# A change to a kernel

A Trainium2 kernel in raw Bass. Each change is traced through the code before it is run; then its result is given, and at the end why.

## The inputs

From the reference program:

~~~python
D_MODEL = 1024
BATCH = 1
SEQ = 512
DEPTH = 1
DEC_BATCH = 8
DEC_SEQ = 8
PAST_LEN = 1024
PAGE_SIZE = 128
SSM_WIDTH = D_MODEL // 2
SSM_GROUP = 16
SSM_GROUPS = SSM_WIDTH // SSM_GROUP
SSM_STATE = 64
N_HEADS = 8
N_KV_HEADS = 2
Q_PER_KV = N_HEADS // N_KV_HEADS
HEAD_DIM = 64
ATTN_WIDTH = N_HEADS * HEAD_DIM
KV_WIDTH = N_KV_HEADS * HEAD_DIM
WINDOW = 128
ROPE_DIM = HEAD_DIM // 4
ROPE_THETA = 500000.0
SPLITS = [SSM_WIDTH, SSM_WIDTH + ATTN_WIDTH, SSM_WIDTH + ATTN_WIDTH + KV_WIDTH,
          SSM_WIDTH + ATTN_WIDTH + 2 * KV_WIDTH, SSM_WIDTH + ATTN_WIDTH + 2 * KV_WIDTH + D_MODEL]
IN_WIDTH = SSM_WIDTH + ATTN_WIDTH + 2 * KV_WIDTH + 2 * D_MODEL
PEER_HEADS = 8
PEER_KEYS = 128
PEER_EXPERTS = PEER_KEYS * PEER_KEYS
PEER_KEY_DIM = 128
PEER_HALF = PEER_KEY_DIM // 2
PEER_TOPK = 16
PEER_BLOCK = 128
ALPHA = (2.0 * DEPTH) ** 0.25
BETA = (8.0 * DEPTH) ** -0.25
LN_EPS = 1e-5
NEG_INF = -1e30
kernel_name = "hybrid_s5_swa_peer_deepnorm_step"
~~~

The reference program's inputs, by name, type and shape:

~~~text
x_prompt: float32 [1, 512, 1024]
x_sample: float32 [8, 8, 1024]
cache_k_win: float32 [1, 8, 128, 2, 64]
cache_v_win: float32 [1, 8, 128, 2, 64]
state_ssm_re: float32 [1, 8, 32, 64]
state_ssm_im: float32 [1, 8, 32, 64]
w_in: float32 [1, 1024, 3328]
b_in: float32 [1, 3328]
ssm_a_re: float32 [1, 32, 64]
ssm_a_im: float32 [1, 32, 64]
ssm_log_dt: float32 [1, 32]
ssm_b_re: float32 [1, 32, 64, 16]
ssm_b_im: float32 [1, 32, 64, 16]
ssm_c_re: float32 [1, 32, 16, 64]
ssm_c_im: float32 [1, 32, 16, 64]
ssm_d: float32 [1, 512]
w_glu: float32 [1, 512, 2048]
b_glu: float32 [1, 2048]
attn_sinks: float32 [1, 8]
w_attn_up: float32 [1, 512, 1024]
w_out: float32 [1, 1024, 1024]
ln1_g: float32 [1, 1024]
ln1_b: float32 [1, 1024]
peer_wq: float32 [1, 1024, 1024]
peer_k1: float32 [1, 8, 128, 64]
peer_k2: float32 [1, 8, 128, 64]
peer_u: float32 [1, 16384, 1024]
peer_v: float32 [1, 16384, 1024]
ln2_g: float32 [1, 1024]
ln2_b: float32 [1, 1024]
~~~

## The kernel

This version passes the check below. Parts that the changes do not touch are left out, as marked.

~~~python
import math
from contextlib import ExitStack
import numpy as np
import concourse.bass as bass
from concourse import mybir
F32, U32 = mybir.dt.float32, mybir.dt.uint32
ALU, ACT = mybir.AluOpType, mybir.ActivationFunctionType
AX = mybir.AxisListType.X
DM, SEQ, NSEQ, STEP, PAST = 1024, 512, 8, 8, 1024
SSM, G, GC, NS = 512, 32, 16, 64
NH, NKV, HD, WIN, ROPE = 8, 2, 64, 128, 16
HP = NH // NKV
NE, KEYS, TOPK, HALF = 16384, 128, 16, 64
TOK = NSEQ * STEP + SEQ
CH = TOK // STEP
GP = G // 2
KT = DM // 128
ALPHA, EPS, NEG = 2.0 ** 0.25, 1e-5, -1e30
TILES = [(0, 64)] + [(64 + 128 * j, 128) for j in range(4)]
GROUPS = [[0, 1], [2, 3, 4]]
GC0 = [(0, 192), (192, 384)]
CHUNKS = [(0, 24), (24, 48)]
# ... lines 23 to 29 stand in the diff
          ("cc", 2 * GP * GC), ("k12", NH * KEYS), ("maskp", 2 * WIN), ("masks", 2 * (WIN + 64)),
          ("rope", 5 * ROPE), ("h0", 2 * GP * NSEQ), ("bu", 4), ("bgs", 8), ("bga", 8), ("bglu", 16),
          ("sinkp", NH), ("sinks", NKV), ("dskip", G * GC), ("iota", TOPK), ("bqkv", 768)]
SM, _c = {}, 0
for _n, _w in _SMALL:
    SM[_n] = (_c, _c + _w)
    _c += _w
SMC = _c
def n_slots(t):
    return 64 if t == 0 else 128
def schedule():
    s = [("tables",), ("u",), ("ut",), ("uc",), ("qkv", 0), ("qkv", 1), ("turn", 0), ("turn", 1), ("wt",), ("k",), ("ws",),
         ("rec", 0), ("ss",), ("gates", 0), ("gates", 1), ("pvs",), ("s", 0, 0), ("gates", 2), ("gates", 3), ("pv", 0, 0),
         ("s", 0, 1), ("gates", 4), ("gates", 5), ("pv", 0, 1), ("gates", 6), ("gates", 7), ("y", 0), ("ht", 0), ("rec", 1)]
    s += [("merge", 0, m) for m in range(8)]
    s += [("y", 1), ("ht", 1), ("wo", 0), ("wo", 1), ("xt", 0), ("xt", 1)] + [("wq", 0, h) for h in range(8)]
    s += [("sc", 1, 0), ("sc", 1, 1)] + [("top", 1, h) for h in range(8)] + [("choose", 1, i) for i in range(3)]
    tops = [[("sc", 0, 0), ("top", 0, 0)]] + [[("top", 0, h)] for h in (1, 2)] + [[("top", 0, 3), ("sc", 0, 1)]]
    tops += [[("top", 0, h)] for h in (4, 5, 6, 7)] + [[("choose", 0, 0)], [("choose", 0, 1)], [("choose", 0, 2), ("fold",)]]
    mix = [[("qkv", 2)], [("qkv", 3)], [("qkv", 4)], [("turn", 2), ("turn", 3), ("turn", 4), ("s", 1, 0)]]
    parts = [(j, kv) for j in range(1, 4) for kv in range(2)]
    for n, (j, kv) in enumerate(parts):
        mix.append([("pv", j, kv)] + ([("s", *parts[n + 1])] if n + 1 < len(parts) else []))
    for m in range(8):
        mix += [[("merge", 1, m)], []]
    mix += [[("wo", 2)], [("wo", 3), ("xt", 2)], [("wo", 4), ("xt", 3)], [("xt", 4), ("wq", 1, 0)]]
# ... lines 56 to 63 stand in the diff
        n = n_slots(t) // CHK
        nxt = [("sc", t + 1, 0), ("sc", t + 1, 1)] + [("top", t + 1, h) for h in range(8)] + [("choose", t + 1, i) for i in range(3)]
        for c in range(n):
            s.append(("peer", t, c))
            if c == 0 and t != ORDER[0]:
                s.append(("final", ORDER[ORDER.index(t) - 1]))
            if t in ORDER[:2]:
                at += per
                while b and at >= 1 - 1e-9:
                    s += b.pop(0)
                    at -= 1
            elif t < 4 and c >= 2 and c % 2 == 0 and nxt:
                s.append(nxt.pop(0))
        s.append(("last", t))
        if t == ORDER[1]:
            for x in b:
                s += x
    s.append(("final", ORDER[-1]))
    return s
def mixer_first(items):
    out, held = [], None
    for item in items:
        if item[0] in ("peer", "last") and held:
            out.append(held)
            held = None
        if item[0] == "peer":
            held = item
            out.append(("before", *item[1:]))
        else:
            out.append(item)
    return out + ([held] if held else [])
def item_jobs(item):
    k, a, ad = item[0], item[1:], "AD"
    if k == "u":
        return [(("u", c, m), "A", [("u", m)]) for c in range(2) for m in range(4)]
    if k in ("ut", "uc"):
        return [((k, i), "A", []) for i in range(8)]
    if k in ("wt", "k", "ws"):
        return [((k, i // 4, i % 4), ad[i % 2], []) for i in range(8)]
    if k == "y":
        return [(("y", a[0], i // 4, i % 4), "A", []) for i in range(8)]
    if k == "ht":
        return [(("ht", a[0], i // 2, i % 2), "A", []) for i in range(8)]
    if k == "qkv":
        g = a[0] > 1
        return [(("q", a[0]), "D", [(g, "q", i) for i in range(4)]), (("kv", a[0]), "D", [(g, "kv", i) for i in range(2)])]
    if k == "turn":
        return [(("qt", a[0]), "A", []), (("kt", a[0]), "A", [])]
    if k == "ss":
        return [(("ss", i // 2, i % 2), "D", []) for i in range(4)]
    if k == "pvs":
        return [(("spc",), "A", []), (("spn",), "A", []), (("so",), "D", [])]
    if k == "s":
        return [(("s", *a, hf), "D", []) for hf in range(2)]
    if k == "pv":
        return [(("pt", *a, i), "A", []) for i in range(2)] + [(("o", *a), "D", [])]
    if k == "gates":
        return [((w, 0, a[0]), "A", [(0, w, a[0])]) for w in ("gs", "ga")]
    if k == "merge":
        g, m = a
        jobs = [((w, g, m), "A", [(g, w, m)]) for w in ("gs", "ga")] if g else []
        return jobs + [(("gb", g, m), "A", [(g, "glu", m)]), (("gl", g, m), "D", [(g, "glu", m)]), (("up", g, m), "D", [(g, "up", m // 2)])]
    if k == "wo":
        return [(("wo", a[0], hf), "D", [(a[0] > 1, "wo", i) for i in range(8)]) for hf in range(2)]
    if k == "xt":
        return [(("xt", a[0], hf), "A", []) for hf in range(2)]
    if k == "wq":
        return [(("wq", *a), ad[a[1] % 2], [(a[0], "wq", a[1])])]
    if k == "sc":
        return [(("sc", a[0], side, a[1]), "S", []) for side in range(2)]
    if k == "last":
        return [(("po", a[0], hf), "D", []) for hf in range(2)]
    return []
class Plan:
    def __init__(self):
        self.items = schedule()
# ... lines 140 to 145 stand in the diff
            self.index[item] = kinds[item[0]]
            for key, who, pieces in item_jobs(item):
                if key[0] == "po":
                    bank = 6 + key[2]
                elif key[0] == "sc":
                    bank = key[2] + (4 if key[3] == 0 or key[1] == 0 else 6 if key[1] == 1 else 2)
                elif at < window:
                    bank, turn = turn % 8, turn + 1
                else:
                    bank, turn = turn % 4, turn + 1
                n += key[0] != "po"
                counts[who] += 1
                self.filled[key], self.drained[key], self.bank[key] = n, (who, counts[who]), bank
                self.before[key] = last.get(bank)
                last[bank] = (who, counts[who])
                for p in pieces:
                    p = (int(p[0]), *p[1:]) if len(p) == 3 else (0, *p)
# ... lines 163 to 169 stand in the diff
    piece_no = {p: i for i, p in enumerate(pieces)}
    ctx = ExitStack()
    with ctx:
        def sb(name, shape, dt=F32):
            return ctx.enter_context(nc.sbuf_tensor(name, shape, dt))
        def sem(name):
            return ctx.enter_context(nc.semaphore(name))
        wring = sb("wring", [128, RING, 1024])
        small = sb("small", [128, SMC])
        xT = sb("xT", [128, KT, TOK])
        hgT = sb("hgT", [128, 4, TOK])
        R = sb("region", [128, 31944])
        fin = sb("fin", [128, 2, GP, 1 + NSEQ])
        cx = sb("cx", [128, 10, 2, GP])
        stat = sb("stat", [128, 80])
        Bb = sb("Bbar", [128, 2, GP, GC])
        pw = sb("powers", [128, 2, GP, 9])
        a8 = sb("a8", [128, 2, 2, GP])
        def s(name, *dims):
            a, b = SM[name]
            v = small[:, a:b]
            if len(dims) == 2:
                v = v.rearrange("p (a b) -> p a b", a=dims[0])
            if len(dims) == 3:
                v = v.rearrange("p (a b c) -> p a b c", a=dims[0], b=dims[1])
            return v
        def view(at, *dims):
            v = R[:, at:at + math.prod(dims)]
            if len(dims) == 2:
                v = v.rearrange("p (a b) -> p a b", a=dims[0])
            if len(dims) == 3:
                v = v.rearrange("p (a b c) -> p a b c", a=dims[0], b=dims[1])
            if len(dims) == 4:
                v = v.rearrange("p (a b c d) -> p a b c d", a=dims[0], b=dims[1], c=dims[2])
            return v
        ident = s("ident")
        AB = view(0, 2, GP, STEP, GC)
        T1, T2 = view(4096, 8, 9, GC), view(4096 + 1152, 8, 9, GC)
        CA = view(6400, 2, GP, 9, GC)
        Wm = view(11008, 2, GP, 128)
        Tm = view(15104, G, 128)
        u_tok = view(19200, G, STEP, GC)
        y_tok = view(19200, STEP, G, GC)
        Kt = view(19200, G, STEP, GC)
        uT = view(23296, 4, TOK)
        U = view(25600, G, CH)
        H = view(27904, 2, GP, CH + 1)
        Wst = view(0, 2, GP, CH)
        eye_d, st1, st2 = view(5376, G, GC), view(5888, 2, GP, NSEQ), view(6144, 2, GP, NSEQ)
        early = hgT[:, :, :].rearrange("p a b -> p (a b)")
        zt = [early[:, 0:768]] + [view(a, 768) for a in (30240, 23936, 24704, 25472)]
        qs = early[:, 768:1024].rearrange("p (b n) -> p b n", b=NSEQ)
        qTg = [early[:, 1024:1536].rearrange("p (h n) -> p h n", h=4), view(26240, 4, 384)]
        oTg = [view(4352, 4, 192), view(26240, 4, 384)]
        kT, rt = view(31008, TOK), view(31584, 4, 10, 8)
        Pg, Psm = [view(2304, 4, 2 * WIN), view(27776, 4, 2 * WIN)], view(2304, 4, WIN + 64)
        PTg = [view(3328, 2, 4, 128), view(28800, 2, 4, 128)]
        kc, vc = view(23296, NSEQ, WIN), view(23296 + 1024, NSEQ, WIN)
        sg = view(11008, 2, 8, 192)
        gateg = [view(2304, 2, 1, 192), view(23936, 2, 3, 384)]
        partg = [view(2688, 2, 192), view(30848, 2, 384)]
        mTg = [view(23296, KT, 192), view(27776, KT, 384)]
        q2Tg = [view(26240, NH, 192), view(23936, NH, 384)]
        ln1, ln2 = view(13312, 2, DM), view(15360, 2, DM)
        x1 = view(8192, 5, DM)
        ring_u = [view(1024 * i, DM) for i in range(GR1)] + [wring[:, i, :] for i in range(6)]
        ring_v = [view(1024 * (GR1 + i), DM) for i in range(GR1)] + [wring[:, 6 + i, :] for i in range(2)] + \
                 [view(27008 + 1024 * i, DM) for i in range(4)]
        diag = view(17408, DR, 128)
        cand = view(18432, TOPK, TOPK)
        eq = view(18432, NH * TOPK // 2, TOPK)
        acc = view(19456, DM)
        scr = view(20480, 256)
        v16, i16f = view(20736, 2, NH, TOPK), view(20992, 2, NH, TOPK)
        top = view(21248, NH, TOPK)
        posf, ef = view(21376, 2, NH * TOPK), view(21632, 2, NH * TOPK)
        gts, gtf = view(21888, 2, 128), view(22144, 64)
        hdot, hact, aact = view(22208, 2, 128), view(22464, 2, 128), view(22720, 2, 128)
        i16 = view(22976, 2, NH, TOPK).bitcast(U32)
        pos = view(23232, NH, TOPK).bitcast(U32)
        pos2 = view(23360, 2, NH * TOPK).bitcast(U32)
        idx, idxf = view(23616, 2, 128).bitcast(U32), view(23872, 64).bitcast(U32)
        bank = [ctx.enter_context(nc.psum_tensor(f"bank{i}", [128, 512], F32)) for i in range(8)]
        filled = sem("bank_filled")
        drained = {"D": sem("bank_drained_by_vector"), "A": sem("bank_drained_by_scalar"), "S": sem("scores_read_by_vector")}
        w_here = [sem(f"weights_in_slot{i}") for i in range(RING)]
        small_in, xT_in, caches_in, x_in, ln_in = (sem(n) for n in ("small_in", "xT_in", "caches_in", "x_in", "ln_in"))
        xT2_in, x2_in, ln2_in = sem("xT2_in"), sem("x2_in"), sem("ln2_in")
        vstep, astep = sem("vector_step"), sem("scalar_step")
        tables_ready = sem("ssm_tables_ready")
        toep_zero = sem("toeplitz_zeroed")
        kernel_ready = sem("impulse_response_ready")
        toep_in = sem("toeplitz_placed")
        states_ready = sem("chunk_states_ready")
        roped = sem("rotary_done")
        scored = sem("scores_masked")
        expd_s = sem("exponentials_ready")
        probs = sem("probabilities_ready")
        sig = sem("gates_ready")
        merged = sem("merged_part_ready")
        var_s, std_s = sem("variance_ready"), sem("deviation_ready")
        x1_s = sem("x1_tile_ready")
        sc_s, sce_s = sem("top_scores_ready"), sem("top_exponentials_ready")
        idx_s = sem("expert_indices_ready")
        fold_in = sem("folded_sample_in")
        g_u = [sem(f"u_rows_in{i}") for i in range(GR2)]
        g_v = [sem(f"v_rows_in{i}") for i in range(GR2)]
        dots, v_used, v_used_d = sem("u_dot_done"), sem("v_rows_used"), sem("v_rows_used_by_vector")
        act_s, a_s, diag_s = sem("gelu_ready"), sem("activation_ready"), sem("diagonal_ready")
        y_s, y_out = sem("y_tile_ready"), sem("y_stored")
        kv_out, ssm_out, win_out = sem("kv_stored"), sem("ssm_stored"), sem("cached_window_stored")
        block = ctx.enter_context(nc.Block())
        def wait_item(eng, item):
            f, d, a, sc = plan.passed[item]
            eng.wait_ge(filled, f)
            eng.wait_ge(drained["D"], d)
            eng.wait_ge(drained["A"], a)
            if sc:
                eng.wait_ge(drained["S"], sc)
        def group(t):
            return int(t > 1)
        def rel(t):
            return TILES[t][0] - GC0[group(t)][0]
# ... lines 293 to 305 stand in the diff
            eng.wait_ge(v_used_d if on_dve[q] else v_used, by_dve[q] if on_dve[q] else by_pe[q])
        @block.sync
        def _(sp):
            xv = io["xT"].rearrange("(k p) n -> p k n", p=128)
            sp.dma_start(xT[:, :, 0:192], xv[:, :, 0:192]).then_inc(xT_in, 16)
            for i, p in enumerate(pieces):
                if i == 1:
                    sp.dma_start(xT[:, :, 192:TOK], xv[:, :, 192:TOK]).then_inc(xT2_in, 16)
                if i >= RING:
                    sp.wait_ge(filled, plan.filled[plan.last_use[pieces[i - RING]]])
                if p == (1, "wo", 0):
                    wait_item(sp, ("sc", 0, 1))
                    for t in GROUPS[1]:
                        t0, tn = TILES[t]
                        sp.dma_start(x1[0:tn, t, :], io["x"][t0:t0 + tn, :]).then_inc(x2_in, 16)
                sp.dma_start(wring[:, i % RING, :], io["w"][i]).then_inc(w_here[i % RING], 16)
        @block.gpsimd
        def _(pool):
            nc.gpsimd.memset(Tm[:, :, :], 0.0).then_inc(toep_zero, 1)
            for c, o in (("ckn", "kws"), ("cvn", "vws")):
                pool.dma_start(io[o][:, 0:WIN - STEP, :], io[c][:, STEP:WIN, :]).then_inc(win_out, 16)
            wait_item(pool, ("ut",))
            pool.dma_start(kc, io["kcT"]).then_inc(caches_in, 16)
            pool.dma_start(vc, io["vc"]).then_inc(caches_in, 16)
            pool.wait_ge(toep_zero, 1)
            pool.wait_ge(kernel_ready, 1)
            for i in range(STEP):
                pool.dma_start(Tm[16 * i:16 * i + 16, :, GC * i:128],
                               Kt.rearrange("p g j c -> p g (j c)")[0:16, :, 0:128 - GC * i]).then_inc(toep_in, 16)
            wait_item(pool, ("ht", 1))
            for t in GROUPS[0]:
                t0, tn = TILES[t]
                pool.dma_start(x1[0:tn, t, :], io["x"][t0:t0 + tn, :]).then_inc(x_in, 16)
            pool.dma_start(ln1, io["lnp"].rearrange("p (a b) -> p a b", a=4)[:, 0:2, :]).then_inc(ln_in, 16)
            pool.wait_ge(states_ready, 3)
            pool.dma_start(io["ssm"], fin[:, :, :, :].rearrange("p a b c -> p (a b c)")).then_inc(ssm_out, 16)
            pool.dma_start(ln2, io["lnp"].rearrange("p (a b) -> p a b", a=4)[:, 2:4, :]).then_inc(ln2_in, 16)
            for n, t in enumerate(ORDER):
                ns, base = n_slots(t), slot_base[t]
                pool.wait_ge(idx_s, n + 1)
                if t == 0:
                    pool.wait_ge(fold_in, 16 * 5)
                if t == 2:
                    wait_item(pool, ("wq", 1, 7))
                ind = idxf if t == 0 else idx[:, n % 2, :]
                def u_row(k):
                    q = base + k
                    if before[q] is not None:
                        pool.wait_ge(dots, before[q] + 1)
                    pool.indirect_dma_start(ring_u[place[q]], None, io["pu"],
                                            bass.IndirectOffsetOnAxis(ind[:, k:k + 1], 0)).then_inc(g_u[place[q]], 16)
                def v_row(k):
                    q = base + k
                    if before[q] is not None:
                        wait_v_used(pool, before[q])
                    pool.indirect_dma_start(ring_v[place[q]], None, io["pv"],
                                            bass.IndirectOffsetOnAxis(ind[:, k:k + 1], 0)).then_inc(g_v[place[q]], 16)
                for k in range(ns):
                    u_row(k)
                    if k >= CHK:
                        v_row(k - CHK)
                for k in range(ns - CHK, ns):
                    v_row(k)
        @block.tensor
        def _(pe):
            def enter(key):
                if plan.before[key]:
                    who, n = plan.before[key]
                    pe.wait_ge(drained[who], n)
# ... lines 375 to 383 left out
            def do_u():
                for c, (c0, cn) in enumerate(GC0):
# ... lines 386 to 539 left out
                last.then_inc(filled, 1)
            def rows_of(what, g, m):
                c0, cn = GC0[g]
                src, k0, kn = {"gs": (xT, 0, 8), "ga": (xT, 0, 8), "gb": (hgT, 4, 4), "gl": (hgT, 0, 4), "up": (oTg[g], 4 * (m % 2), 4)}[what]
                s0 = 0 if what == "up" else c0
                b = enter((what, g, m))
                w = (arrived(g, "up", m // 2) if what == "up" else arrived(g, "glu", m) if what in ("gb", "gl")
                     else arrived(g, what, m)).rearrange("p (k n) -> p k n", k=8)
                for k in range(kn):
                    last = mm(b[:, 0:cn], w[:, k0 + k, :], src[:, k, s0:s0 + cn], start=k == 0, stop=k == kn - 1)
                last.then_inc(filled, 1)
            def do_gates(m):
                rows_of("gs", 0, m)
                rows_of("ga", 0, m)
            def do_merge(g, m):
                if m == 0:
                    after(("o", 3 if g else 0, 1))
                    after(("ht", g, 3, 1))
                for what in (("gs", "ga") if g else ()) + ("gb", "gl", "up"):
                    rows_of(what, g, m)
            def do_wo(t):
                g, tn = group(t), TILES[t][1]
                after(("up", g, 7))
                for hf in range(2):
                    b = enter(("wo", t, hf))
                    for k in range(KT):
                        w = arrived(g, "wo", k)
                        last = mm(b[0:tn, :], mTg[g][:, k, rel(t):rel(t) + tn], w[:, 512 * hf:512 * hf + 512], start=k == 0, stop=k == KT - 1)
                    last.then_inc(filled, 1)
            def do_xt(t):
                tn = TILES[t][1]
                pe.wait_ge(x1_s, plan.index[("wo", t)])
                for hf in range(2):
                    b = enter(("xt", t, hf))
                    for i in range(4):
                        k = 4 * hf + i
                        last = tr(b[:, 128 * i:128 * i + tn], x1[0:tn, t, 128 * k:128 * k + 128], ident[0:tn, 0:tn])
                    last.then_inc(filled, 1)
            def do_wq(g, h):
                c0, cn = GC0[g]
                after(("xt", GROUPS[g][-1], 1))
                b = enter(("wq", g, h))
                w = arrived(g, "wq", h).rearrange("p (k n) -> p k n", k=8)
                for k in range(KT):
                    last = mm(b[:, 0:cn], w[:, k, :], xT[:, k, c0:c0 + cn], start=k == 0, stop=k == KT - 1)
                last.then_inc(filled, 1)
            def do_sc(t, i):
                g, tn = group(t), TILES[t][1]
                after(("wq", g, 6))
                after(("wq", g, 7))
                k12 = s("k12", NH, KEYS)
                for side in range(2):
                    rows = slice(64 * side, 64 * side + 64)
                    b = enter(("sc", t, side, i))
                    for h in range(4):
                        last = mm(b[0:tn, 128 * h:128 * h + 128], q2Tg[g][rows, 4 * i + h, rel(t):rel(t) + tn], k12[rows, 4 * i + h, :],
                                  start=True, stop=True)
                    last.then_inc(filled, 1)
            def weigh(t, c):
                tn, ns, base = TILES[t][1], n_slots(t), slot_base[t]
                for k in range(CHK * c, CHK * c + CHK):
                    q = base + k
                    if k == 0:
                        enter(("po", t, 0)), enter(("po", t, 1))
                    if on_dve[q]:
                        continue
                    d = q - by_dve[q]
                    pe.wait_ge(diag_s, d + 1)
# ... lines 608 to 614 stand in the diff
                    for hf in range(2):
                        last = mm(bank[6 + hf][0:tn, :], s("fold") if t == 0 else ident, acc[:, 512 * hf:512 * hf + 512],
                                  start=False, stop=True)
                    last.then_inc(v_used, 1)
            def do_peer(t, c):
                if c:
                    weigh(t, c - 1)
            def do_last(t):
                weigh(t, n_slots(t) // CHK - 1)
            here = {"u": do_u, "ut": do_ut, "uc": do_uc, "wt": do_wt, "k": do_k, "ws": do_ws, "y": do_y, "ht": do_ht, "qkv": do_qkv,
                    "turn": do_turn, "ss": do_ss, "pvs": do_pvs, "s": do_s, "pv": do_pv, "gates": do_gates, "merge": do_merge,
                    "wo": do_wo, "xt": do_xt, "wq": do_wq, "sc": do_sc, "peer": do_peer, "last": do_last}
            for item in mixer_first(plan.items):
                if item[0] in here:
                    here[item[0]](*item[1:])
        @block.vector
        def _(dve):
            V = nc.vector
            steps = [0]
            def step(ins):
                steps[0] += 1
                ins.then_inc(vstep, 1)
                dve.wait_ge(vstep, steps[0])
            def drain(key, ins):
                who, n = plan.drained[key]
                ins.then_inc(drained[who], 1)
                dve.wait_ge(drained[who], n)
            def full(key):
                dve.wait_ge(filled, plan.filled[key])
                return bank[plan.bank[key]]
            def cmul(out, x, y, t1, t2):
                n = x.shape[2]
                step(V.tensor_tensor(t1, x, y[:, 0:1, :].broadcast_to([128, 2, n]), ALU.mult))
                step(V.tensor_tensor(t2, x[:, 1::-1, :], y[:, 1:2, :].broadcast_to([128, 2, n]), ALU.mult))
                step(V.tensor_tensor(out[:, 0, :], t1[:, 0, :], t2[:, 0, :], ALU.subtract))
                step(V.tensor_tensor(out[:, 1, :], t1[:, 1, :], t2[:, 1, :], ALU.add))
            ta, tb, w, wk, T, E = (cx[:, i, :, :] for i in range(6))
            a_, num = cx[:, 6, :, :], cx[:, 8, :, :]
            def do_tables():
                dve.wait_ge(small_in, 16)
                dve.wait_ge(astep, 1)
                step(V.tensor_copy(a_[:, 0, :], s("are")))
                step(V.tensor_copy(a_[:, 1, :], s("aim")))
                step(V.scalar_tensor_tensor(out=w, in0=a_, scalar=1.0 / 256, in1=cx[:, 7, 0:1, :].broadcast_to([128, 2, GP]),
                                            op0=ALU.mult, op1=ALU.mult))
                step(V.tensor_scalar(T, w, 1.0 / 8, None, ALU.mult))
                step(V.tensor_scalar(T[:, 0, :], T[:, 0, :], 1.0, None, ALU.add))
                for k in range(7, 0, -1):
                    step(V.tensor_scalar(wk, w, 1.0 / k, None, ALU.mult))
                    cmul(T, wk, T, ta, tb)
                    if k > 1:
                        step(V.tensor_scalar(T[:, 0, :], T[:, 0, :], 1.0, None, ALU.add))
                step(V.tensor_copy(E, T))
                for _ in range(8):
                    step(V.tensor_copy(wk, E))
                    step(V.tensor_scalar(wk[:, 0, :], wk[:, 0, :], 2.0, None, ALU.add))
                    cmul(E, wk, E, ta, tb)
                step(V.tensor_tensor(ta, a_, a_, ALU.mult))
                step(V.tensor_tensor(tb[:, 0, :], ta[:, 0, :], ta[:, 1, :], ALU.add))
                step(V.reciprocal(tb[:, 1, :], tb[:, 0, :]))
                step(V.tensor_tensor(wk, a_, tb[:, 1:2, :].broadcast_to([128, 2, GP]), ALU.mult))
                step(V.tensor_scalar(wk[:, 1, :], wk[:, 1, :], -1.0, None, ALU.mult))
                cmul(num, E, wk, ta, tb)
                bb, cc = s("bb", 2, GP * GC).rearrange("p a (g c) -> p a g c", c=GC), s("cc", 2, GP * GC).rearrange("p a (g c) -> p a g c", c=GC)
                small1 = T1.rearrange("p a b c -> p (a b c)")[:, 0:256].rearrange("p (g c) -> p g c", c=GC)
                small2 = T2.rearrange("p a b c -> p (a b c)")[:, 0:256].rearrange("p (g c) -> p g c", c=GC)
                def over_c(x):
                    return x.unsqueeze(2).broadcast_to([128, GP, GC])
# ... lines 683 to 724 left out
            def do_k():
# ... lines 726 to 731 left out
                dve.wait_ge(drained["A"], plan.drained[("k", 1, 2)][1])
# ... lines 733 to 739 left out
            def do_rec(part):
                dve.wait_ge(drained["A"], plan.drained[("ws", 1, 2)][1])
# ... lines 742 to 829 left out
            def do_merge(g, m):
# ... lines 831 to 837 left out
                dve.wait_ge(drained["A"], plan.drained[("gb", g, m)][1])
# ... lines 839 to 870 left out
                    b = full(("wq", g, h))
                    drain(("wq", g, h), V.tensor_copy(q2Tg[g][:, h, :], b[:, 0:GC0[g][1]]))
            def top_keys(t, h):
                tn = TILES[t][1]
                for side in range(2):
                    b = full(("sc", t, side, h // 4))
                    sc = b[0:tn, 128 * (h % 4):128 * (h % 4) + 128]
                    va, vb = v16[0:tn, side, h, 0:8], v16[0:tn, side, h, 8:16]
                    ia, ib = i16[0:tn, side, h, 0:8], i16[0:tn, side, h, 8:16]
                    rest = scr[0:tn, 0:128]
                    step(V.max(out=va, in_=sc))
                    step(V.max_index(out=ia, in_max=va, in_values=sc))
                    ins = V.match_replace(out=rest, in_to_replace=va, in_values=sc, imm_value=-3.0e38)
                    drain(("sc", t, side, h // 4), ins) if h % 4 == 3 else step(ins)
                    step(V.max(out=vb, in_=rest))
                    step(V.max_index(out=ib, in_max=vb, in_values=rest))
                cd = cand[0:tn].rearrange("p a b -> p (a b)")
                step(V.tensor_tensor(cand[0:tn], v16[0:tn, 0, h, :].unsqueeze(2).broadcast_to([tn, TOPK, TOPK]),
                                     v16[0:tn, 1, h, :].unsqueeze(1).broadcast_to([tn, TOPK, TOPK]), ALU.add))
                rest = scr[0:tn, 0:256]
                step(V.max(out=top[0:tn, h, 0:8], in_=cd))
                step(V.max_index(out=pos[0:tn, h, 0:8], in_max=top[0:tn, h, 0:8], in_values=cd))
                step(V.match_replace(out=rest, in_to_replace=top[0:tn, h, 0:8], in_values=cd, imm_value=-3.0e38))
                step(V.max(out=top[0:tn, h, 8:16], in_=rest))
                step(V.max_index(out=pos[0:tn, h, 8:16], in_max=top[0:tn, h, 8:16], in_values=rest))
            def do_choose(t, part):
                n, tn = ORDER.index(t), TILES[t][1]
                gt = gts[0:tn, n % 2, :].rearrange("p (h k) -> p h k", h=NH)
                if part == 0:
                    V.tensor_tensor(gt, top[0:tn], top[0:tn, :, 0:1].broadcast_to([tn, NH, TOPK]), ALU.subtract).then_inc(sc_s, 1)
                    step(V.tensor_scalar(pos2[0:tn, 0, :], pos[0:tn].rearrange("p h k -> p (h k)"), 4, None, ALU.logical_shift_right))
                    step(V.tensor_scalar(pos2[0:tn, 1, :], pos[0:tn].rearrange("p h k -> p (h k)"), 15, None, ALU.bitwise_and))
                    step(V.tensor_copy(posf[0:tn], pos2[0:tn]))
                    step(V.tensor_copy(i16f[0:tn], i16[0:tn]))
                if part < 2:
                    for side in range(2):
                        half = slice(64 * part, 64 * part + 64)
                        heads = eq[0:tn].rearrange("p (h k) a -> p h k a", h=NH // 2)
                        step(V.tensor_tensor(eq[0:tn], posf[0:tn, side, half].unsqueeze(2).broadcast_to([tn, 64, TOPK]),
                                             s("iota")[0:tn].unsqueeze(1).broadcast_to([tn, 64, TOPK]), ALU.is_equal))
                        step(V.tensor_tensor(heads, heads, i16f[0:tn, side, 4 * part:4 * part + 4].unsqueeze(2).broadcast_to(
                                             [tn, NH // 2, TOPK, TOPK]), ALU.mult))
                        step(V.tensor_reduce(ef[0:tn, side, half], eq[0:tn], AX, ALU.add))
                    return
                step(V.scalar_tensor_tensor(out=ef[0:tn, 0, :], in0=ef[0:tn, 0, :], scalar=float(KEYS), in1=ef[0:tn, 1, :],
                                            op0=ALU.mult, op1=ALU.add))
                step(V.tensor_copy(idx[0:tn, n % 2, :], ef[0:tn, 0, :]))
                dve.wait_ge(sce_s, n + 1)
                sm, rs = stat[0:tn, 20:28], stat[0:tn, 28:36]
                step(V.tensor_reduce(sm, gt, AX, ALU.add))
                step(V.reciprocal(rs, sm))
                V.tensor_tensor(gt, gt, rs.unsqueeze(2).broadcast_to([tn, NH, TOPK]), ALU.mult).then_inc(idx_s, 1)
                dve.wait_ge(idx_s, n + 1)
            def do_top(t, h):
                if (t, h) == (ORDER[0], 0):
                    wait_item(dve, ("ht", 1))
                top_keys(t, h)
            done = [0]
            def gated(t, c):
                n = ORDER.index(t)
                gt = gtf if t == 0 else gts[:, n % 2, :]
                done[0] += 1
                dve.wait_ge(act_s, done[0])
                k = slice(CHK * c, CHK * c + CHK)
                V.tensor_tensor(aact[:, n % 2, k], hact[:, n % 2, k], gt[:, k], ALU.mult).then_inc(a_s, 1)
            def add_row(t, k):
                n, q = ORDER.index(t), slot_base[t] + k
                if not on_dve[q]:
# ... lines 939 to 945 stand in the diff
                else:
                    dve.wait_ge(v_used_d, by_dve[q] - 1)
                    V.scalar_tensor_tensor(out=acc, in0=ring_v[place[q]], scalar=aact[:, n % 2, k:k + 1], in1=acc,
                                           op0=ALU.mult, op1=ALU.add).then_inc(v_used_d, 1)
            def do_peer(t, c):
                n, base = ORDER.index(t), slot_base[t]
                if t == 0 and c == 0:
                    dve.wait_ge(fold_in, 16 * 5)
                for k in range(CHK * c, CHK * c + CHK):
                    q = base + k
                    dve.wait_ge(g_u[place[q]], 16 * nth[q])
                    V.tensor_tensor_reduce(out=ring_u[place[q]], in0=ring_u[place[q]], in1=x1[:, t, :], scale=1.0, scalar=0.0,
                                           op0=ALU.mult, op1=ALU.add, accum_out=hdot[:, n % 2, k:k + 1]).then_inc(dots, 1)
                    if c:
                        if k == CHK * c:
                            gated(t, c - 1)
                        add_row(t, k - CHK)
            def do_last(t):
                gated(t, n_slots(t) // CHK - 1)
                for k in range(n_slots(t) - CHK, n_slots(t)):
                    add_row(t, k)
            def do_final(t):
                tn = TILES[t][1]
                dve.wait_ge(v_used, by_pe[slot_base[t] + n_slots(t) - 1] + (t < 2))
                dve.wait_ge(ln2_in, 16)
                for hf in range(2):
                    half = slice(512 * hf, 512 * hf + 512)
                    drain(("po", t, hf), V.scalar_tensor_tensor(out=x1[0:tn, t, half], in0=x1[0:tn, t, half], scalar=ALPHA,
                                                                in1=bank[6 + hf][0:tn, :], op0=ALU.mult, op1=ALU.add))
                layer_norm(x1[0:tn, t, :], x1[0:tn, t, :], tn, ln2).then_inc(y_s, 1)
            here = {"tables": do_tables, "wt": do_wt, "k": do_k, "ws": do_ws, "rec": do_rec, "qkv": do_qkv, "ss": do_ss, "pvs": do_pvs,
                    "s": do_s, "pv": do_pv, "merge": do_merge, "wo": do_wo, "wq": do_wq, "top": do_top, "choose": do_choose,
                    "peer": do_peer, "last": do_last, "final": do_final}
            for item in plan.items:
                if item[0] in here:
                    here[item[0]](*item[1:])
        @block.scalar
        def _(act):
            S = nc.scalar
            steps = [0]
            def step(ins):
                steps[0] += 1
                ins.then_inc(astep, 1)
                act.wait_ge(astep, steps[0])
            def drain(key, ins):
                who, n = plan.drained[key]
                ins.then_inc(drained["A"], 1)
                act.wait_ge(drained["A"], n)
            def full(key):
                act.wait_ge(filled, plan.filled[key])
                return bank[plan.bank[key]]
            def copy(out, in_):
                return S.activation(out, in_, ACT.Copy)
            def do_tables():
                act.dma_start(small[:, :], io["small"]).then_inc(small_in, 16)
                act.wait_ge(small_in, 16)
                step(S.activation(cx[:, 7, 0, :], s("ldt"), ACT.Exp))
            def do_u():
                for c, (c0, cn) in enumerate(GC0):
                    for m in range(4):
                        b = full(("u", c, m))
                        drain(("u", c, m), S.activation(uT[:, m, c0:c0 + cn], b[:, 0:cn], ACT.Identity, bias=s("bu")[:, m:m + 1]))
            def do_ut():
                for i in range(8):
                    b = full(("ut", i))
                    drain(("ut", i), copy(u_tok[0:CH, :, i, :], b[0:CH, :].rearrange("p (g c) -> p g c", c=GC)))
            def do_uc():
                for i in range(8):
                    b = full(("uc", i))
# ... lines 1015 to 1031 left out
            def do_y(part):
# ... lines 1033 to 1037 left out
                for par in range(2):
                    for i in range(4):
                        b = full(("y", part, par, i))
                        drain(("y", part, par, i), S.activation(y_tok[0:cn, :, 8 * i + par:8 * i + par + 7:2, :].rearrange("p j g c -> p g j c"),
# ... lines 1042 to 1072 left out
            def exponentials(n, scores, width):
                act.wait_ge(scored, n)
                step(S.activation(stat[:, 8:8 + width], stat[:, 8:8 + width], ACT.Exp))
                S.activation(scores, scores, ACT.Exp).then_inc(expd_s, 1)
# ... lines 1077 to 1092 left out
            def do_gates(m):
                if m == 0:
                    wait_item(act, ("ws",))
                for i, what in enumerate(("gs", "ga")):
                    b = full((what, 0, m))
                    drain((what, 0, m), S.activation(sg[:, i, m], b[:, 0:192], ACT.Sigmoid, bias=s("b" + what)[:, m:m + 1]))
            def do_merge(g, m):
# ... lines 1100 to 1105 left out
                if m >= 2:
                    act.wait_ge(drained["D"], plan.drained[("up", g, m - 2)][1])
                for i, what in enumerate((("gs", "ga") if g else ()) + ("gb",)):
                    bias = s("bglu")[:, 8 + m:9 + m] if what == "gb" else s("b" + what)[:, m:m + 1]
                    b = full((what, g, m))
                    drain((what, g, m), S.activation(gt[:, i], b[:, 0:cn], ACT.Sigmoid, bias=bias))
            norms = [0]
            def deviation(tn):
                norms[0] += 1
                act.wait_ge(var_s, norms[0])
                S.activation(stat[0:tn, 79:80], stat[0:tn, 78:79], ACT.Sqrt).then_inc(std_s, 1)
# ... lines 1117 to 1129 left out
            def do_choose(t, part):
# ... lines 1131 to 1134 left out
                S.activation(gts[0:tn, n % 2, :], gts[0:tn, n % 2, :], ACT.Exp).then_inc(sce_s, 1)
# ... lines 1136 to 1145 left out
            def diagonals(t, c):
                n, tn, base = ORDER.index(t), TILES[t][1], slot_base[t]
# ... lines 1148 to 1150 left out
                for k in range(CHK * c, CHK * c + CHK):
                    q = base + k
                    if on_dve[q]:
# ... lines 1154 to 1157 left out
                    diag_slot.append(q)
                    S.activation(diag[:, d % DR, 0:tn], eye, ACT.Copy, scale=aact[:, n % 2, k:k + 1]).then_inc(diag_s, 1)
            def do_peer(t, c):
                n, base = ORDER.index(t), slot_base[t]
                act.wait_ge(dots, base + CHK * c + CHK)
                k = slice(CHK * c, CHK * c + CHK)
                S.activation(hact[:, n % 2, k], hdot[:, n % 2, k], ACT.Gelu).then_inc(act_s, 1)
# ... lines 1165 to 1167 left out
            def do_last(t):
                diagonals(t, n_slots(t) // CHK - 1)
# ... lines 1170 to 1178 left out
            for item in mixer_first(plan.items):
                if item[0] in here:
                    here[item[0]](*item[1:])
# ... lines 1182 to 1185 left out
def packed_inputs(I):
# ... lines 1187 to 1213 left out
    for t, (t0, tn) in enumerate(TILES):
# ... lines 1215 to 1268 left out
~~~

## The check

Each version is built for the chip and then run in the instruction-level simulator with its race detector on. The run must end, and the outputs must be finite and agree with the reference within bounds. A version can fail by a data race, a semaphore race, a deadlock, NaN or inf, wrong values, a read of memory that it has not written, or a refusal by the build. The simulator fills memory that was never written with NaN and refuses most reads of bytes that still belong to an earlier tile.

## Change 1, to the kernel above

~~~diff
--- before.py
+++ after.py
@@ -23,7 +23,7 @@
 ORDER = [1, 0, 2, 3, 4]
 RING = 8
 GR1, GR2 = 4, 10
-V_SHARE = (1, 4, 7)
+V_SHARE = {1: [2] * 7 + [5] * 9, 0: [5] * 2 + [3] * 4 + [1] * 2}
 DR = 8
 CHK = 4
 _SMALL = [("ident", 128), ("fold", 64), ("are", GP), ("aim", GP), ("ldt", GP), ("bb", 2 * GP * GC),
@@ -56,8 +56,11 @@
     mix += [[("wq", 1, h)] for h in range(1, 8)]
     mix += [[("sc", 2, 0), ("sc", 2, 1), ("top", 2, 0)]] + [[("top", 2, h)] for h in range(1, 8)] + [[("choose", 2, i)] for i in range(3)]
     b = []
-    while mix:
-        b += ([tops.pop(0)] if tops else []) + [mix.pop(0)]
+    for n, entry in enumerate(mix):
+        if tops and (n < 4 or not entry):
+            b.append(tops.pop(0))
+        if entry:
+            b.append(entry)
     steps = [("peer", t, c) for t in ORDER[:2] for c in range(n_slots(t) // CHK)]
     per, at = len(b) / len(steps), 0.0
     for t in ORDER:
@@ -140,6 +143,7 @@
         self.filled, self.drained, self.before, self.bank = {}, {}, {}, {}
         self.passed, self.index, self.pieces, self.last_use = {}, {}, [], {}
         window = self.items.index(("peer", ORDER[0], 0))
+        scores_read = 0
         last, n, counts, turn, kinds = {}, 0, {"D": 0, "A": 0, "S": 0}, 0, {}
         for at, item in enumerate(self.items):
             kinds[item[0]] = kinds.get(item[0], 0) + 1
@@ -163,7 +167,9 @@
                     if p not in self.last_use:
                         self.pieces.append(p)
                     self.last_use[p] = key
-            self.passed[item] = (n, counts["D"], counts["A"], counts["S"])
+            if item[0] == "top" and item[2] % 4 == 3:
+                scores_read += 2
+            self.passed[item] = (n, counts["D"], counts["A"], scores_read)
 def hybrid_step(nc, io):
     plan = Plan()
     pieces = plan.pieces
@@ -293,13 +299,14 @@
         slot_base, place, nth, before, by_pe, by_dve, on_dve = {}, [], [], [], [], [], []
         for t in ORDER:
             slot_base[t] = len(place)
+            share = V_SHARE.get(t, [0] * (n_slots(t) // 8))
             for k in range(n_slots(t)):
                 q = len(place)
                 place.append(q % GR1 if t < 2 else (q - slot_base[2]) % GR2)
                 earlier = [i for i in range(max(0, q - 2 * GR2), q) if place[i] == place[q]]
                 before.append(earlier[-1] if earlier else None)
                 nth.append(nth[earlier[-1]] + 1 if earlier else 1)
-                on_dve.append(t < 2 and k % 8 in V_SHARE)
+                on_dve.append((k % 8 + 1) * share[k // 8] // 8 > k % 8 * share[k // 8] // 8)
                 by_dve.append(sum(on_dve))
                 by_pe.append(q + 1 - by_dve[q] + min(len(slot_base) - 1, 2))
         def wait_v_used(eng, q):
@@ -608,7 +615,7 @@
                     pe.wait_ge(g_v[place[q]], 16 * nth[q])
                     for hf in range(2):
                         last = mm(bank[6 + hf][0:tn, :], diag[:, d % DR, 0:tn], ring_v[place[q]][:, 512 * hf:512 * hf + 512],
-                                  start=k == 0, stop=t > 1 and k == ns - 1)
+                                  start=k == 0, stop=t not in V_SHARE and k == ns - 1)
                     last.then_inc(v_used, 1)
                 if c == ns // CHK - 1 and t < 2:
                     pe.wait_ge(v_used_d, by_dve[base + ns - 1])
@@ -939,7 +946,7 @@
                     return
                 dve.wait_ge(a_s, done[0])
                 dve.wait_ge(g_v[place[q]], 16 * nth[q])
-                if k == V_SHARE[0]:
+                if not any(on_dve[slot_base[t]:q]):
                     if n:
                         dve.wait_ge(v_used, by_pe[slot_base[t] - 1] + 1)
                     V.tensor_scalar(acc, ring_v[place[q]], aact[:, n % 2, k:k + 1], None, ALU.mult).then_inc(v_used_d, 1)
~~~

### Trace

1. The hunks, in order.
 - Hunk 1: `V_SHARE` becomes a dict, 16 shares for tile 1 and 8 for tile 0. It decides which V rows go to the vector engine (`acc`, `v_used_d`) and which to the tensor engine (`diag`, banks 6/7, `v_used`).
 - Hunk 2: the list `b` is built differently. Tile 0's `top`/`choose`/`fold` entries move among the group-1 mixer items.
 - Hunks 3 and 4: the fourth field of `plan.passed` becomes `scores_read`, used by `wait_item` on `drained["S"]`.
 - Hunk 5: `on_dve` is computed from the shares.
 - Hunk 6: the `stop` flag test changes.
 - Hunk 7: the test for the first row put in `acc` changes.

2. Share lengths. `share[k // 8]` with 128 slots indexes 0..15, and `[2] * 7 + [5] * 9` has 16. With 64 slots it indexes 0..7, and 2+4+2 = 8. Other tiles get 16 zeros. No index goes out of bounds.

3. The `on_dve` formula by hand, with j = k % 8.
 - Share 2 marks j = 3, 7.
 - Share 5: floors of 5(j+1)/8 are 0,1,1,2,3,3,4,5, so j = 1, 3, 4, 6, 7.
 - Share 3 marks j = 2, 5, 7. Share 1 marks j = 7. Share 0 marks none.
 - Tile 1 gets 14+45 = 59 vector rows and 69 tensor rows; tile 0 gets 10+12+2 = 24 and 40.

4. Can k = 0 fall to the vector engine, so that `start=k == 0` never executes and banks 6/7 keep old sums? For j = 0 the floor of share/8 is 0 for every share below 8, so slot 0 always goes to the tensor engine. `enter(("po", t, 0))` also sits before the `continue`. The first matmul clears the written bits, which the Trainium skill's PSUM page requires of a group's first matmul.

5. `stop=t not in V_SHARE and k == ns - 1`: the keys are 1 and 0, the same set as `t <= 1`. For those tiles the closing matmul is the one on `acc` with `stop=True`. Slot ns-1 has j = 7 and goes to vector there; for tiles 2..4 it is a tensor row and stops normally.

6. Semaphore totals. `by_pe[q] = q + 1 - by_dve[q] + min(len(slot_base) - 1, 2)`. At tile 1's last slot that is 128-59+0 = 69, and the `acc` matmul brings `v_used` to 70. Tile 0's first slot gives q = 128: 129-59+1 = 71, which is the next increment. Tile 0's last: 192-83+1 = 110, and its `acc` matmul makes 111. `do_final` waits `by_pe[...] + (t < 2)`: 70 and 111. Tile 2 begins at 193-83+2 = 112. The counts agree.

7. `acc` reuse. Is the initial write always the multiply without the old `acc`? `any(on_dve[slot_base[t]:q])` is false exactly at the first vector row: k = 3 in tile 1 and k = 1 in tile 0. For n = 1 the write waits `v_used >= by_pe[127] + 1` = 70, which only the finished `acc` matmul reaches. Later rows wait `v_used_d >= by_dve[q] - 1`, so each read-modify-write follows the previous. The tensor engine reads `acc` after `v_used_d` reaches `by_dve[base + ns - 1]`, 59 and 83. Closed.

8. V-ring reuse. `wait_v_used` picks the semaphore by the owner of the previous slot in the same place, so mixed ownership is covered. Could the new split starve the gathers? In chunk c, the dot of 4c+3 needs `u_row` issued after `v_row(4c-2)`, whose place was last used by slot 4c-6, chunk c-2. Vector rows of c-2 finish in `do_peer(c-1)`, and tensor rows in `weigh(t, c-2)`, held only until the end of that step's items. No ring cycle appears. `d = q - by_dve[q]` still numbers tensor rows consecutively for `diag_s`; part of the scalar-side slot wait is left out.

9. The `b` list. `mix` has 4 + 6 + 16 + 4 + 7 + 1 + 7 + 3 = 48 entries, 8 of them empty. Tops pop at n = 0..3 and at the empties: 4 + 7 = 11, the full list; the eighth empty finds none. So len(b) = 51, and per = 51/48 = 1.0625 is exact in binary. All entries are popped by step 48, and nothing is left after `("last", 0)`, where vector drains would be numbered after the undrained `po`.

10. Is tile 0's choice done before `("peer", 0, 0)`? The third `choose` entry stands at index 27 (8 + 6 + 13). 28 entries are reached at step 27, chunk 26 of tile 1's 32. `("fold",)` follows there, ahead of tile 0. The gather waits `idx_s >= 2` and `fold_in` of 80, neither of which precedes its producers in program order.

11. Does `sc 0 1` still precede the overwriting of its input? `q2Tg[0]` is at 26240..27776 and so is `qTg[1]`, written by the turns in mix entry 3. At n = 3 the top entry containing `("sc", 0, 1)` is appended before that mix entry, the reason for `n < 4`. The scalar wait guarding that turn lies in left-out lines; the schedule order there does not change.

12. Moved tops against the merges. `top_keys` and `choose` write 18432..23872; `gateg[1]` starts at 23936, `mTg[1]` at 27776, and x1 ends at 13312. `cand` and `eq` end at or before 19456, where `acc` begins. Score banks 4/5 are outside the `turn % 4` ring. No new overlap exists.

13. `choose 2` occupies b indices 48..50, late in tile 0. It writes `gts[:, 0]` and `idx[:, 0]`, last used by tile 1, whose gathers and `gated` calls precede on both engines. Tile 0 reads `gtf` and `idxf`. Closed.

14. `scores_read`. Each `top` with h of 3 or 7 adds 2, matching the two `drain(("sc", ...))` calls at `h % 4 == 3`. At `("sc", 0, 1)` the value is 4 + 2 = 6 instead of 8. Does the sync wait there lose protection? It guards x1 tiles 2..4 at 10240..13312, which share no bytes with the score banks or `scr`, and the filled, D and A counts are kept. At `("wq", 1, 7)` the value is 8 as before. At items lying between `sc 0 1` and the second half of the tops, the old 8 would have demanded later tops, and the new 6 does not. The weaker count removes a possible cycle; PSUM reuse stays on `plan.before`.

15. Forecast. The riskiest new access is the vector engine's write of `acc` at tile 0's k = 1, closed by the wait for `v_used` 70. Second is the weaker S wait, closed by disjoint addresses. Some waits in the mixer code are left out, and remain the only doubt. A clean run is expected.

Verdict before the run: it passes the check (chance of passing: 82 in 100).

### Result

The version passed the check.

## Why change 1 passed

A near version deadlocked:

~~~text
DeadlockException: Deadlock detected!
simulate(): machine quiescent with 5 timeline(s) still parked — deadlock:
  Core 0: DVE waits for an instruction of its own.
  Core 0: DVE is stuck at I-11235 (EventSemaphore, just before kernel.py:843): scores_read_by_vector (Sem103) is 6 and must be >= 8. DVE I-11506 (MatchReplace, kernel.py:887) would add 1, but comes 168 instructions after this wait, on the same engine; 13 more instructions would add to it.
[cut]
~~~

From that version to this one:

~~~diff
--- before.py
+++ after.py
@@ -144,4 +144,5 @@
         self.passed, self.index, self.pieces, self.last_use = {}, {}, [], {}
         window = self.items.index(("peer", ORDER[0], 0))
+        scores_read = 0
         last, n, counts, turn, kinds = {}, 0, {"D": 0, "A": 0, "S": 0}, 0, {}
         for at, item in enumerate(self.items):
@@ -167,5 +168,7 @@
                         self.pieces.append(p)
                     self.last_use[p] = key
-            self.passed[item] = (n, counts["D"], counts["A"], counts["S"])
+            if item[0] == "top" and item[2] % 4 == 3:
+                scores_read += 2
+            self.passed[item] = (n, counts["D"], counts["A"], scores_read)
 def hybrid_step(nc, io):
     plan = Plan()
~~~

The place most likely to break was the rebuilt `b` list. Group-1 merges begin at b index 14, while tile 0's `top` h = 4 to 7 sit at 15, 17, 19 and 21, between them. A vector-engine `wait_item` there may name an item after `("sc", 0, 1)` but ahead of `top` h = 7.

Under the near version's `counts["S"]`, passing `("sc", 0, 1)` records 4 + 4 = 8, because the score jobs are counted at the `sc` item. The drains come only in `top_keys`, under `if h % 4 == 3`. By then the vector engine had made 4 for tile 1 and 2 at `top` h = 3, which is the message's 6. The two missing increments, one per side, lie in `top` h = 7, behind the wait on the same in-order engine: "DVE waits for an instruction of its own". The lines match by offset: the stuck wait is likely in `do_merge`, in left-out lines.

`scores_read += 2` under `item[0] == "top" and item[2] % 4 == 3` records 6 there, matching what program order has drained. The old alternation put all eight `top` items before the first merge, so 8 was already reached. The rule comes from code and message: of its own engine's increments, a wait may count only those that program order places before it.

The trace in hindsight. Step 14 decided it: 6 instead of 8 at `("sc", 0, 1)`, where the old 8 "would have demanded later tops". The near run confirms exactly those two values. Step 15 ranked the write of `acc` as riskiest and closed the S wait by disjoint addresses, which concerns data rather than the self-wait that the near version hit. Steps 9 and 10 recount correctly: 48 entries of `mix`, 51 of `b`, third `choose` at index 27. Steps 8, 11 and 15 left doubt over unprinted waits: the diagonal slots, the turn into `qTg[1]`, and the mixer. The pass settles these for the simulator. A run on a chip: not run.

To carry over. When work that releases a semaphore is moved later in a static schedule, recompute each planned wait value from the items that make the increments, and check that no engine waits for an increment further down its own stream.
